# A change to a kernel

A Trainium2 kernel in raw Bass. Each change is traced through the code before it is run; then its result is given, and at the end why.

## The inputs

From the reference program:

~~~python
D_MODEL = 1024
BATCH = 1
SEQ = 512
DEPTH = 1
DEC_BATCH = 8
DEC_SEQ = 8
PAST_LEN = 4096
PAGE_SIZE = 128
D_MIX = D_MODEL
D_HGRN = D_MIX // 2
HGRN_HEADS = 4
HGRN_DK = D_HGRN // HGRN_HEADS
HGRN_DV = D_HGRN // HGRN_HEADS
HGRN_CHUNK = 32
D_SSM = D_MIX - D_HGRN
SSM_GROUP = 16
SSM_GROUPS = D_SSM // SSM_GROUP
SSM_STATE = 64
D_IN = 4 * D_HGRN + D_SSM
MOE_GROUPS = 4
MOE_PER_GROUP = 8
MOE_TOP_K = 2
D_EXPERT = D_MODEL // 4
EPS = 1e-6
DT_MIN = 1e-3
DT_MAX = 1e-1
MAX_REAL = -1e-4
kernel_name = 'hybrid_hgrn2_s5_hmoe_step'
~~~

## The kernel

This version passes the check below. Parts that the changes do not touch are left out, as marked.

~~~python
from contextlib import ExitStack
import concourse.bass as bass
from concourse import mybir
F32 = mybir.dt.float32
U32 = mybir.dt.uint32
I32 = mybir.dt.int32
ALU = mybir.AluOpType
ACT = mybir.ActivationFunctionType
AX = mybir.AxisListType.X
PI = 3.141592653589793
def decoder_step(nc, a, o):
    P = 128
    D = a["x_prompt"].shape[2]
    TP = a["x_prompt"].shape[1]
    NB, TS = a["x_sample"].shape[0], a["x_sample"].shape[1]
    NS = NB * TS
    NT = TP + NS
    PT = TP // P
    TILES = PT + 1
    ROWS = [P] * PT + [NS]
    C9 = 1 + NB
    KC = D // P
    H = a["state_hgrn"].shape[2]
    DH = H * P
    CH = 32
    NCH = TP // CH
    G, NP = a["ssm_a_re"].shape[1:]
    GH = a["ssm_d"].shape[2]
    NPAIR = G // 2
    SF = G * GH // P
    L = 4
# ... lines 32 to 35 left out
    E = NG * NE
    DE = a["moe_w_gate"].shape[4]
    EPS = 1e-6
    CAP = P // 2
    PAIRS = E // 2
    with ExitStack() as ctx:
        def sem(name):
            return ctx.enter_context(nc.semaphore(name))
        SLOT = KC * 512
# ... lines 45 to 52 left out
        def at(off, n, rows=P):
            return sb[0:rows, off:off + n]
# ... lines 55 to 59 left out
        EXT = 4 * SLOT
        MIXT = take(KC * NT)
        mixT = v2(MIXT, KC, NT)
        MAIN = take(0)
# ... lines 64 to 71 left out
        ident = at(take(P), P)
# ... lines 73 to 89 left out
        ss = at(take(8), 8)
        rs = at(take(8), 8)
# ... lines 92 to 94 left out
        OV = top[0]
# ... lines 96 to 108 left out
        before = maskP
# ... lines 110 to 113 left out
        flagf, flag = at(take(1), 1), at(take(1), 1)
        iota128 = at(take(P), P)
# ... lines 116 to 126 left out
        RT = {}
# ... lines 128 to 135 left out
        iota = at(take(E), E)
# ... lines 137 to 168 left out
        STATES = 5
        Sr = [v2(off, H, P) for off in (EXT + 2560, EXT + 3072, EXT + 3584, EXT + 7168, EXT + 7680)]
        mtok = [at(EXT + 4096 + 512 * k, DH) for k in range(2)]
        TMP = EXT + 5120
        lf = [at(MIXT + NT * h, NT) for h in range(H)]
        cum, d2, Ex, Kh = [[at(off + NT * k, NT) for off in (TMP, EXT + 2560)] for k in range(4)]
        S0 = [v3(off, 4, H, P) for off in (TMP, OV)]
# ... lines 176 to 179 left out
        y2 = v2(HT, SF, NT)
        sqy = v2(HT + 2304, SF, NT)
        rsy = at(G_ + D, NT)
        x = v2(MAIN, TILES, D)
        acc = v2(MAIN + TILES * D, TILES, D)
        g1b = v2(MAIN + TILES * D + 2 * D, 2, D)
        g2b = v2(MAIN + 2 * TILES * D, 2, D)
        sfb = v2(MAIN + 2 * TILES * D + 2 * D, 2, D)
        cfb = v2(MAIN + 2 * TILES * D + 4 * D, 2, D)
        xn2 = [at(MAIN + TILES * D + D * k, D) for k in range(2)]
        gffn = at(MAIN + TILES * D + 4 * D, D)
        B2b, A2b = sfb, cfb
        XG = MAIN + TILES * D
        xg = [at(off, D) for off in (XG, XG + D, MIXT + 2 * D, MIXT + 3 * D)]
# ... lines 194 to 200 stand in the diff
        rh = [v3(TB + TILES * PAIRS * (2 + 3 * k), TILES, 3, PAIRS) for k in range(2)]
        gidx, sidx, wtab = (at(TB + 8 * TILES * PAIRS + PAIRS * k, PAIRS) for k in range(3))
        LG = NG + E
        lgT = at(MAIN + TILES * D + 2 * D, NT, LG)
        hot = [[at(MAIN + TILES * D + 2 * D + 640 + P * (TILES * k + t), P) for t in range(TILES)] for k in range(2)]
# ... lines 206 to 208 left out
        assert 2 * TILES * D + 6 * D <= HT + KC * NT - MAIN
        banks = ctx.enter_context(nc.psum_tensor("ps", [P, 8 * 512], F32))
        HALF = NT // 2
        ps = [banks[:, 512 * k:512 * (k + 1)] for k in range(8)]
        W = [banks[:, 1024:3072].rearrange("p (q n) -> p q n", q=4)[:, :, NC * k:NC * (k + 1)] for k in range(2)]
# ... lines 214 to 231 left out
        HOME = [0, 1, 2, 3, 0, 1, 2, 3, 0, 1, 2, 0, 2, 0, 2, 3, 0, 2, 3, 0, 2, 3, 1, 0]
# ... lines 233 to 238 left out
        fin_in = [sem(f"y_rows_in{t}") for t in range(TILES)]
# ... lines 240 to 244 left out
        def both(b):
            return banks[:, 512 * b:512 * (b + 2)].rearrange("p (k n) -> p k n", k=2)[:, :, 0:HALF]
        S = {n: sem(n) for n in (
            "lgT_mm", "lgT_out", "xr_last_in", "gated", "identity", "b_used", "fin_stored", "bc_g2", "q_ready", "cmask", "oml", "s5_ca", "s5_K", "s5_Kout", "s5_y", "ada_stored", "bc_g1", "bc_h2", "bc_fin",
            "c_in", "prm_in", "x_in", "bc_in", "small_in", "const", "const_step",
            "ada_mm", "ada_piece", "ada_out", "csig", "cact", "ssq", "ms", "rms", "xn_ready",
            "tr_h", "h_dve", "h_act", "mod1", "act_step", "dve_step",
            "prm_exp", "prm_dve", "bc_tr", "bc_out", "proj_mm", "proj_act", "proj_dve",
            "s5_mat", "s5_tr", "s5_trout", "s5_W", "s5_X", "s5_Y", "s5_Yout", "s5_gin", "s5_g",
# ... lines 254 to 265 stand in the diff
            if n < 8:
                return S["proj_mm"], (4, 8, 12, 17)[n - 4]
            if n == 9:
# ... lines 269 to 272 left out
        ada_dram = nc.dram_tensor("conditioning_rows", [8, 1, D], F32, kind="Internal").ap()
        ada_tok = nc.dram_tensor("conditioning_of_tokens", [8, NB, TS, D], F32, kind="Internal").ap()
        h2_dram = nc.dram_tensor("h2_rows", [NT, D], F32, kind="Internal").ap()
        y_dram = nc.dram_tensor("y_rows", [2 * NT, D], F32, kind="Internal").ap()
        NOWHERE = 4096
        block = ctx.enter_context(nc.Block())
        def store_rows(eng, v, done):
            q = 32 * (v % 4)
            eng.dma_start(ada_dram[v], rows8[q:q + 1, v // 4, :]).then_inc(done, 16)
            eng.dma_start(ada_tok[v], sb[q + 1:q + C9, ROWS8 + D * (v // 4):ROWS8 + D * (v // 4 + 1)].unsqueeze(1)
                          .to_broadcast([NB, TS, D])).then_inc(done, 16)
        def token_rows(eng, v, dst, done):
            eng.dma_start(dst[:, 0, :], ada_dram[v].to_broadcast([P, D])).then_inc(done, 16)
            eng.dma_start(dst[0:NS, 1, :], ada_tok[v].rearrange("b t d -> (b t) d")).then_inc(done, 16)
# ... lines 287 to 295 left out
        def _(sp):
# ... lines 297 to 299 left out
            def pair_piece(e0, k):
                for b in range(2):
                    for u, src in enumerate((gsrc, usrc) if k % 3 < 2 else (dsrc,)):
                        src = src[bass.ds(e0 + b, 1)].rearrange("o p n -> (o p) n")
                        if k % 3 < 2:
                            src = src[:, SLOT // 4 * (k % 3):SLOT // 4 * (k % 3 + 1)]
                            dst = slot[k][:, SLOT // 4 * (2 * b + u):SLOT // 4 * (2 * b + u + 1)]
                        else:
                            dst = slot[k][:, SLOT // 2 * b:SLOT // 2 * (b + 1)]
                        sp.dma_start(dst, src).then_inc(landed[k], 16)
            sp.dma_start(c9[0:1, :], a["c_prompt"]).then_inc(S["c_in"], 16)
            sp.dma_start(sb[1:C9, C9IN:C9IN + D], a["c_sample"]).then_inc(S["c_in"], 16)
            for n in range(N0):
                if n == 1:
                    sp.wait_ge(S["prm_in"], 16 * 12)
                if n >= 4:
                    sp.wait_ge(*used_up(before_in_slot[n][-1]))
                if n == GLU_PIECE:
                    dst = slot[HOME[n]][:, 0:4 * DH].rearrange("p (c n) -> p c n", c=4)
                    src = a["ssm_w_glu"][0].rearrange("(c p) n -> p c n", p=P)
                else:
                    src = pieces[n]
                    dst = slot[HOME[n]].rearrange("p (c n) -> p c n", c=src.shape[1])
                sp.dma_start(dst, src).then_inc(landed[HOME[n]], 16)
                if n == 1:
# ... lines 325 to 333 stand in the diff
            for k in (2, 3, 0, 1):
                sp.wait_ge(*used_up(last_in_slot[k]))
                pair_piece(2 * (k // 3), k)
            sp.wait_ge(S["ada_out"], 20)
            for v in (6, 7):
                store_rows(sp, v, S["fin_stored"])
            sp.wait_ge(S["fin_stored"], 16 * 4)
            sp.wait_ge(S["xn2_ready"], TILES)
            token_rows(sp, 6, sfb, S["bc_fin"])
            token_rows(sp, 7, cfb, S["bc_fin"])
            sp.wait_ge(S["flag"], 1)
            dense = sp.value_load(flag[0:1, :].bitcast(I32), min_val=0, max_val=1)
            with sp.If(dense > 0):
                with sp.Fori(1, E // 4) as i:
                    for k in range(6):
                        used = i * 4 * TILES + 2 * TILES * (k // 3 - 1)
                        if k % 3 == 2:
                            sp.wait_ge(S["y_mm"], used)
                        else:
                            sp.wait_ge(S["gu_mm"], used)
                        pair_piece(i * 4 + 2 * (k // 3), k)
            with sp.Else():
                for n in range(2, PAIRS):
                    k0 = 3 * (n % 2)
                    sp.wait_ge(S["gu_half"], n - 1)
                    pair_piece(2 * n, k0)
                    sp.wait_ge(S["gu_mm"], n - 1)
# ... lines 361 to 371 stand in the diff
            def step(ins):
# ... lines 373 to 384 stand in the diff
                                    pattern=[[CH, P // CH], [1, CH]], channel_multiplier=-1))
            step(pool.affine_select(out=mp, in_=mp, compare_op=ALU.is_ge, fill=0.0, base=0,
                                    pattern=[[-CH, P // CH], [0, CH]], channel_multiplier=1))
            step(pool.memset(maskS, 1.0))
            ms = maskS.rearrange("p (j t) -> p j t", t=TS)
            step(pool.affine_select(out=ms, in_=ms, compare_op=ALU.is_ge, fill=0.0, base=0,
                                    pattern=[[TS, NB], [1, TS]], channel_multiplier=-1))
            step(pool.affine_select(out=ms, in_=ms, compare_op=ALU.is_ge, fill=0.0, base=0,
# ... lines 393 to 396 left out
            pool.affine_select(out=seqm, in_=seqm, compare_op=ALU.is_ge, fill=0.0, base=TS - 1,
                               pattern=[[TS, NB]], channel_multiplier=-1).then_inc(S["const"], 1)
            for k, name in enumerate(("ssm_c_re", "ssm_c_im")):
                src = a[name][0].rearrange("(r g) h p -> r h g p", g=2)
                for half in range(2):
                    for g in range(2):
                        pool.dma_start(crow[:, 2 * k + half, g * NP:(g + 1) * NP],
                                       src[8 * half:8 * half + 8, :, g, :]).then_inc(S["bc_in"], 16)
            for k, name in enumerate(("state_ssm_re", "state_ssm_im")):
                pool.dma_start(xrow[:, k, :], a[name][0].rearrange("b (r g) p -> (b r) (g p)", g=2)).then_inc(S["bc_in"], 16)
            pool.dma_start(ghg, a["hgrn_norm"].to_broadcast([P, DH])).then_inc(S["small_in"], 16)
            pool.dma_start(brt[:, 0:NG], a["moe_b_group"].to_broadcast([P, NG])).then_inc(S["small_in"], 16)
            pool.dma_start(brt[:, NG:], a["moe_b_router"].rearrange("l g e -> l (g e)").to_broadcast([P, E])).then_inc(S["small_in"], 16)
# ... lines 410 to 412 left out
            pool.memset(cmask[:, TP:NT:TS], 0.0).then_inc(S["cmask"], 1)
# ... lines 414 to 422 left out
            for h in range(H):
# ... lines 424 to 426 left out
                ins.then_inc(S["s0_scaled"], 1)
            pool.wait_ge(S["late_in"], 16 * (2 + NG))
            step(pool.iota(iota_i.bitcast(mybir.dt.int32), pattern=[[1, E]], base=0, channel_multiplier=0))
            pool.tensor_copy(iota, iota_i.bitcast(mybir.dt.int32)).then_inc(S["iota"], 1)
# ... lines 431 to 433 left out
            ins.then_inc(S["iota"], 1)
            rki = rk.rearrange("p t e -> p (t e)").bitcast(I32)
            for k in range(2):
                step(pool.iota(rki[:, 0:TILES], pattern=[[P, TILES]], base=NT * k - NOWHERE, channel_multiplier=1))
                step(pool.tensor_copy(tokn[k], rki[:, 0:TILES]))
            step(pool.iota(rki[:, 0:E].rearrange("p (n b) -> p n b", b=2), pattern=[[0, PAIRS], [CAP, 2]], base=0, channel_multiplier=0))
            step(pool.tensor_copy(odd64, rki[:, 0:E]))
            step(pool.iota(rki[:, 0:P], pattern=[[1, P]], base=0, channel_multiplier=0))
            pool.tensor_copy(iota128, rki[:, 0:P]).then_inc(S["iota"], 1)
            pool.wait_ge(S["sc_mask"], TILES)
            step(pool.memset(before, 1.0))
            pool.affine_select(out=before, in_=before, compare_op=ALU.is_gt, fill=0.0, base=0,
                               pattern=[[1, P]], channel_multiplier=-1).then_inc(S["before"], 1)
# ... lines 447 to 453 stand in the diff
            pool.wait_ge(S["flag"], 1)
            dense = pool.value_load(flag[0:1, :].bitcast(I32), min_val=0, max_val=1)
            with pool.If(dense > 0):
                pool.wait_ge(S["xg_init"], 1)
            with pool.Else():
                def at_rows(t_ap):
                    return bass.IndirectOffsetOnAxis(ap=t_ap.bitcast(U32), axis=0)
                def gather(n_):
                    pool.indirect_dma_start(out=xg[n_ % DEEP], out_offset=None, in_=h2_dram,
                                            in_offset=at_rows(gidx[:, n_:n_ + 1]), bounds_check=NT - 1,
                                            oob_is_err=False).then_inc(S[f"xg{n_ % DEEP}"], 16)
                pool.wait_ge(S["tabs"], 1)
# ... lines 466 to 472 stand in the diff
                    pool.wait_ge(S["yb_act"], p_ + 1)
# ... lines 474 to 479 stand in the diff
            def step(ins):
                n[0] += 1
                ins.then_inc(S["act_step"], 1)
# ... lines 483 to 513 left out
            act.activation(par[3], par[1], ACT.Exp, scale=float(L)).then_inc(S["prm_exp"], 1)
# ... lines 515 to 523 left out
                    r = 32 * (v % 4)
                    act.copy(rows8[r:r + C9, v // 4, h * 512:(h + 1) * 512], bank[32 * q:32 * q + C9, :])\
                       .then_inc(S["ada_out"], 1)
            def ada_col(v):
# ... lines 528 to 534 stand in the diff
                act.wait_ge(S["ssq"], t + 1)
            act.wait_ge(S["ms"], 1)
            act.activation(rs[:, 0:TILES], ss[:, 0:TILES], ACT.Sqrt).then_inc(S["rms"], 1)
# ... lines 538 to 541 left out
            for t in range(PT):
                act.wait_ge(S["tr_h"], 2 * t + 2)
                bank = ps[3 + 2 * (t % 2)].rearrange("p (c t) -> p c t", c=4)
                for c in range(4):
                    ins = act.activation(hT[:, 4 + c, t * P:(t + 1) * P], bank[:, c, :], ACT.Identity,
                                         bias=adaT[:, 0, 4 + c, 0:1], scale=A1[:, 4 + c, 0:1])
                ins.then_inc(S["h_act"], 1)
            def proj_cols(unit):
# ... lines 550 to 554 left out
                else:
                    dst = (fT, qT)[unit // 4 - 1][:, unit % 4]
# ... lines 557 to 562 left out
            def proj_rows(unit):
# ... lines 564 to 566 left out
                act.activation((V if unit < 17 else Gt)[0:r, t, :], ps[unit_banks(unit)][0:r, :],
                               ACT.Copy if unit < 17 else ACT.Sigmoid).then_inc(S["proj_act"], 1)
# ... lines 569 to 588 left out
            for r in range(SF):
# ... lines 590 to 605 left out
                act.activation(at(tq[1], NT), at(tq[0], NT), ACT.Sigmoid, scale=1.5957691216057308).then_inc(S["s5_g"], 1)
# ... lines 607 to 613 left out
            for k in range(2):
                act.dma_start(o[("ssm_re_sample", "ssm_im_sample")[k]][0].rearrange("b (r g) p -> (b r) (g p)", g=2),
                              at(FINS + 256 * k, P)).then_inc(S["written"], 16)
                act.dma_start(o[("ssm_re_prompt", "ssm_im_prompt")[k]][0, 0].rearrange("(r g) p -> r (g p)", g=2),
                              at(FINS + 256 * k + P, P, NPAIR)).then_inc(S["written"], 16)
            act.wait_ge(S["s5_y"], 1)
            act.wait_ge(S["oml"], 1)
            for h in range(H):
                act.activation(lf[h], fT[:, h, :], ACT.Ln, scale=oml[:, h:h + 1], bias=lb[:, h:h + 1]).then_inc(S["lf"], 1)
            def exponents(h):
# ... lines 624 to 626 left out
                act.activation(d2[k], d2[k], ACT.Exp, scale=-1.0).then_inc(S["e_ready"], 1)
# ... lines 628 to 630 left out
                act.activation(lf[h], lf[h], ACT.Exp, scale=-1.0).then_inc(S["e_ready"], 1)
            def keys_out(h):
                act.wait_ge(S["kh_tr"], h + 1)
                act.copy(KhT[:, 0:PT, h * P:(h + 1) * P], ps[2][:, :].rearrange("p (t n) -> p t n", t=PT))
                act.copy(KhT[0:NS, PT, h * P:(h + 1) * P], ps[3][0:NS, 0:P]).then_inc(S["kh_out"], 1)
# ... lines 636 to 650 left out
            def load_s0(half):
                act.dma_start(S0[half].rearrange("k b h v -> k (b h) v"),
                              a["state_hgrn"][0, 4 * half:4 * half + 4].rearrange("b h k v -> k (b h) v"))\
                   .then_inc(S["s0_in"], 16)
            load_s0(0)
            load_s0(1)
            def squares(i):
# ... lines 658 to 667 left out
                act.activation(rs[0:r, k:k + H], ss[0:r, k:k + H], ACT.Sqrt).then_inc(S["o_rms"], 1)
            def mixed(i):
                t = ORDER[i]
                r = ROWS[t]
# ... lines 672 to 674 left out
            act.wait_ge(S["written"], 64)
# ... lines 676 to 678 left out
            mixed(1)
            squares(2)
            mixed(2)
# ... lines 682 to 695 stand in the diff
                act.dma_start(wrt[:, g], a["moe_w_router"][0, g].rearrange("(p c) e -> p c e", c=KC)).then_inc(S["late_in"], 16)
            def load_x(t):
                src = a["x_prompt"][0, t * P:(t + 1) * P, :] if t < PT else a["x_sample"].rearrange("b t d -> (b t) d")
                act.dma_start(x[0:ROWS[t], t, :], src).then_inc(S["xr_in" if t < PT else "xr_last_in"], 16)
# ... lines 700 to 702 left out
            for t in range(PT):
                load_x(t)
            act.dma_start(gffn, a["norm_ffn"].to_broadcast([P, D])).then_inc(S["bc_h2"], 16)
# ... lines 706 to 710 left out
            act.activation(rsy, rsy, ACT.Sqrt).then_inc(S["glu_rt"], 1)
# ... lines 712 to 716 left out
            for t in range(TILES):
# ... lines 718 to 722 left out
                act.activation(rs[0:r, t:t + 1], ss[0:r, t:t + 1], ACT.Sqrt).then_inc(S["x2_rt"], 1)
# ... lines 724 to 732 left out
            act.copy(lgT[:, TP:NT], ps[1][0:LG, 0:NS]).then_inc(S["lgT_out"], 1)
            act.wait_ge(S["rt_exp"], 1)
            for t in range(TILES):
                step(act.activation(RT["ge"][:, t, :], RT["gl"][:, t, 0:NG], ACT.Exp, bias=RT["ngm"][:, t:t + 1],
                                    accum_out=RT["gs"][:, t:t + 1]))
# ... lines 738 to 758 left out
            with act.Else():
                def turned(n_):
                    act.wait_ge(S["xt_mm"], 2 * n_ + 2)
                    act.copy(xT[n_ % 2][:, 4:KC, :].rearrange("p c t -> p (c t)"), ps[1][:, :]).then_inc(S["xt_act"], 1)
# ... lines 763 to 766 left out
                gates(0)
                turned(1)
                act.wait_ge(S["tabs"], 3)
# ... lines 770 to 799 stand in the diff
            n = [0]
            def link(ins):
                n[0] += 1
                ins.then_inc(S["dve_step"], 1)
                dve.wait_ge(S["dve_step"], n[0])
            def tt(out, x0, x1, op):
                return dve.tensor_tensor(out, x0, x1, op)
# ... lines 807 to 861 left out
            dve.wait_ge(S["ssq"], TILES)
            dve.tensor_scalar(ss[:, 0:TILES], ss[:, 0:TILES], 1.0 / D, EPS, ALU.mult, ALU.add).then_inc(S["ms"], 1)
            dve.wait_ge(S["rms"], 1)
            link(dve.reciprocal(rs[:, 0:TILES], rs[:, 0:TILES]))
            for t in range(TILES):
                r = ROWS[t]
                dve.tensor_scalar(xin[0:r, t, :], xin[0:r, t, :], rs[0:r, t:t + 1], None, ALU.mult).then_inc(S["xn_ready"], 1)
# ... lines 869 to 935 left out
            dve.wait_ge(S["const"], 1)
# ... lines 937 to 940 left out
            def s5_out_matrices(r):
# ... lines 942 to 944 left out
                p_ = [Pw[k][:, :, sl].rearrange("p j r -> p r j").unsqueeze(3).to_broadcast([P, 4, L + 1, GH]) for k in range(2)]
# ... lines 946 to 954 left out
            def s5_in_matrices(r):
# ... lines 956 to 958 left out
                p_ = [PwR[k][:, :, sl].unsqueeze(3).to_broadcast([P, L, 4, GH]) for k in range(2)]
# ... lines 960 to 976 left out
            for r in range(SF):
# ... lines 978 to 989 left out
                dve.scalar_tensor_tensor(out=Kd[:, 0, :], in0=ident, scalar=prm[:, 64 + r:65 + r], in1=Kd[:, 0, :],
                                         op0=ALU.mult, op1=ALU.add).then_inc(S["s5_D"], 1)
# ... lines 992 to 1026 left out
                tt(at(tq[0], NT), at(tq[0], NT), ybl, ALU.mult).then_inc(S["s5_gin"], 1)
# ... lines 1028 to 1037 left out
            def sums(h):
# ... lines 1039 to 1041 left out
                for c0, c1, w in ((0, TP, CH), (TP, NT, TS)):
                    cv, v1, v2_ = (z[:, c0:c1].rearrange("p (c t) -> p c t", t=w) for z in (cum[k], lf[h], d2[k]))
                    shape = [P, (c1 - c0) // w, w]
                    tt(v1, cv, cv[:, :, w // 2 - 1:w // 2].to_broadcast(shape), ALU.subtract)
                    ins = tt(v2_, cv, cv[:, :, w - 1:w].to_broadcast(shape), ALU.subtract)
# ... lines 1047 to 1052 stand in the diff
                    dve.wait_ge(S["kh_tr"], h - 1)
                link(dve.tensor_scalar(Kh[k], fT[:, h, :], noml[:, h:h + 1], oml[:, h:h + 1], ALU.mult, ALU.add))
                dve.wait_ge(S["e_ready"], 4 * (h + 1))
                dve.tensor_copy(dl[:, h, :], Ex[k][:, CH - 1:TP:CH])
                dve.tensor_copy(dls[:, h, :], Ex[k][:, TP + TS - 1:NT:TS])
# ... lines 1058 to 1077 left out
            def mean_o(i):
                r, k = ROWS[ORDER[i]], 4 * (i % 2)
                dve.wait_ge(S["o_sq"], i + 1)
                dve.tensor_scalar(ss[0:r, k:k + H], ss[0:r, k:k + H], 1.0 / P, EPS, ALU.mult, ALU.add).then_inc(S["o_ms"], 1)
# ... lines 1082 to 1108 left out
            def sample_operands():
# ... lines 1110 to 1115 left out
                ins.then_inc(S["vm_ready"], 1)
            def sample_states():
                for h in range(H):
                    dve.wait_ge(S["us_mm"], h + 1)
                    dve.wait_ge(S["s0_scaled"], h + 1)
# ... lines 1121 to 1123 left out
                    ins.then_inc(S["s0_new"], 1)
# ... lines 1125 to 1164 left out
            dve.wait_ge(S["late_in"], 16 * (2 + NG))
            dve.wait_ge(S["xr_in"], 16 * PT)
# ... lines 1167 to 1171 left out
            for t in range(TILES):
                r, kind = ROWS[t], int(t == PT)
# ... lines 1174 to 1178 left out
                for j in range(2):
                    js = slice(512 * j, 512 * j + 512)
# ... lines 1181 to 1191 left out
                dve.tensor_scalar(ss[0:r, t:t + 1], ss[0:r, t:t + 1], 1.0 / D, EPS, ALU.mult, ALU.add).then_inc(S["x2_ms"], 1)
# ... lines 1193 to 1196 left out
                tt(tmp, tmp, B2b[0:r, kind, :], ALU.add).then_inc(S["xn2_ready"], 1)
# ... lines 1198 to 1201 left out
            dve.wait_ge(S["lg_mm"], 1)
            dve.wait_ge(S["iota"], 2)
# ... lines 1204 to 1221 left out
            for g in range(NG):
                dst = RT["sel"] if g == 0 else RT["st"]
# ... lines 1224 to 1247 left out
            dve.wait_ge(S["SM_ready"], PT)
# ... lines 1249 to 1254 left out
            dve.wait_ge(S["iota"], 3)
# ... lines 1256 to 1266 left out
            for t in range(TILES):
                r = ROWS[t]
                ins = tt(rk[0:r, t, :], ps[1][0:r, E * t:E * (t + 1)], odd64[0:r, :], ALU.add)
            link(ins)
            link(dve.tensor_reduce(flagf, cntf, AX, ALU.max))
            dve.tensor_scalar(flag.bitcast(I32), flagf, float(CAP), None, ALU.is_gt).then_inc(S["flag"], 1)
            for k in range(2):
                link(tt(SM, (comb, cb2)[k], rk, ALU.mult))
                link(dve.tensor_reduce(pos[k], SM, AX, ALU.add))
                for t in range(TILES):
                    dve.tensor_scalar(hot[k][t], iota128, pos[k][:, t:t + 1], None, ALU.is_equal).then_inc(S["hot"], 1)
            dve.wait_ge(S["tab_mm"], 1)
# ... lines 1279 to 1284 stand in the diff
                dve.wait_ge(S["bc_g2"], 32)
                dve.scalar_tensor_tensor(out=cfb[:, 0, :], in0=cfb[:, 0, :], scalar=1.0, in1=gfin, op0=ALU.add, op1=ALU.mult)
                dve.scalar_tensor_tensor(out=cfb[0:NS, 1, :], in0=cfb[0:NS, 1, :], scalar=1.0, in1=gfin[0:NS, :],
                                         op0=ALU.add, op1=ALU.mult).then_inc(S["mod3"], 1)
                dve.wait_ge(S["mod3"], 1)
            dve.wait_ge(S["fin_stored"], 64)
            dve.wait_ge(S["ada_stored"], 128)
            def gate2(t):
                r, kind = ROWS[t], int(t == PT)
                tt(acc[0:r, t, :], acc[0:r, t, :], g2b[0:r, kind, :], ALU.mult).then_inc(S["gated"], 1)
                dve.wait_ge(S["gated"], t + 1)
                tt(x[0:r, t, :], x[0:r, t, :], acc[0:r, t, :], ALU.add).then_inc(S["x3"], 1)
            dense = dve.value_load(flag[0:1, :].bitcast(I32), min_val=0, max_val=1)
            with dve.If(dense > 0):
                dve.wait_ge(h2_sem[0], 16 * 3)
                dve.wait_ge(h2_sem[1], 16 * 2)
                dve.wait_ge(S["xg_init"], 1)
# ... lines 1302 to 1305 left out
                tt(cb2, cb2, RT["w1"].unsqueeze(2).to_broadcast([P, TILES, E]), ALU.mult).then_inc(S["acc_zero"], 1)
# ... lines 1307 to 1309 left out
                with dve.Fori(0, E // 4) as i:
                    base = i * (4 * TILES)
                    def act_unit(k):
# ... lines 1313 to 1316 left out
                        tt(aa[k % 2][0:r, :], ps[k % 2][0:r, DE:], aa[k % 2][0:r, :], ALU.mult).then_inc(S["act_ready"], 1)
                    act_unit(0)
                    for k in range(4 * TILES):
                        t, r = k % TILES, ROWS[k % TILES]
                        if k + 1 < 4 * TILES:
                            act_unit(k + 1)
                        dve.wait_ge(S["y_mm"], base + (k + 1))
                        w = comb[0:r, t, :][:, bass.ds(i * 4 + k // TILES, 1)]
                        for j in range(2):
                            js = slice(512 * j, 512 * j + 512)
                            ins = dve.scalar_tensor_tensor(out=acc[0:r, t, js], in0=ps[4 + 2 * (k % 2) + j][0:r, :], scalar=w,
                                                           in1=acc[0:r, t, js], op0=ALU.mult, op1=ALU.add)
                        ins.then_inc(S["y_acc"], 1)
                dve.wait_ge(S["y_acc"], E * TILES)
                final_gains()
# ... lines 1332 to 1337 stand in the diff
                def acts(n_):
                    dve.wait_ge(S["g_sig"], n_ + 1)
                    tt(aa[n_ % 2], ps[2 + n_ % 2][:, 0:DE], sg[n_ % 2], ALU.mult).then_inc(S["gs_mul"], 1)
                    dve.wait_ge(S["gs_mul"], n_ + 1)
                    tt(aa[n_ % 2], ps[2 + n_ % 2][:, DE:], aa[n_ % 2], ALU.mult).then_inc(S["act_ready"], 1)
                turned(0)
                acts(0)
# ... lines 1345 to 1373 stand in the diff
            def mm(out, lhsT, rhs, start, stop):
                return pe.matmul(out, lhsT, rhs, start=start, stop=stop, skip_group_check=True)
            ada_n = [0]
# ... lines 1377 to 1385 left out
            pe.wait_ge(S["identity"], 1)
# ... lines 1387 to 1393 left out
            pe.transpose(bank[:, 0:PARAMS], prow, ident[0:PARAMS, 0:PARAMS]).then_inc(S["ada_mm"], 1)
# ... lines 1395 to 1445 left out
            pe.wait_ge(S["h_act"], PT)
# ... lines 1447 to 1484 left out
            for k in range(2):
                pe.transpose(ps[7][:, P * k:P * (k + 1)], xrow[:, k, :], ident).then_inc(S["bc_tr"], 1)
# ... lines 1487 to 1581 left out
            def state_inputs(t):
                for h in range(H):
                    hs = slice(P * h, P * (h + 1))
                    for j in range(4):
                        js = slice(32 * j, 32 * j + 32)
# ... lines 1587 to 1705 left out
            for t in range(TILES):
                if t + 1 < TILES:
                    out_proj(t + 1)
                if t == PT:
# ... lines 1710 to 1713 left out
                    pe.wait_ge(S["h2_act"], PT)
# ... lines 1715 to 1727 left out
            ins.then_inc(S["lg_mm"], 1)
            def ranks():
                pe.wait_ge(S["before"], 1)
                for t in range(TILES + 1):
                    r = ROWS[t] if t < TILES else P
                    out = ps[1][0:r, E * t:E * (t + 1)]
                    pe.wait_ge(S["SM_ready"], max(1, min(t, PT)))
# ... lines 1735 to 1742 left out
            for k in range(2):
                for t in range(TILES):
                    r = ROWS[t]
                    pe.wait_ge(S["hot"], TILES * k + t + 1)
# ... lines 1747 to 1757 left out
            with pe.If(dense > 0):
                with pe.Fori(0, E // 4) as i:
                    base = i * (4 * TILES)
                    def gate_up(k):
# ... lines 1762 to 1767 left out
                        if k >= 2:
                            pe.wait_ge(S["act_ready"], base + (k - 1))
# ... lines 1770 to 1774 left out
                    for k in range(4 * TILES):
# ... lines 1776 to 1779 left out
                        pe.wait_ge(S["act_ready"], base + (k + 1))
# ... lines 1781 to 1794 left out
                        ins.then_inc(S["y_mm"], 1)
            with pe.Else():
                def turn(n_):
                    pe.wait_ge(S[f"xg{n_ % DEEP}"], 16 * (n_ // DEEP + 1))
                    if n_ >= 1:
                        pe.wait_ge(S["xt_dve"], n_)
                        pe.wait_ge(S["xt_act"], n_)
                    turn_tile(0, xg[n_ % DEEP], (ps[0], ps[1]), S["xt_mm"])
                def gate_up(n_):
                    k0 = 3 * (n_ % 2)
                    pe.wait_ge(S["xt_dve"], n_ + 1)
                    pe.wait_ge(S["xt_act"], n_ + 1)
                    if n_ >= 2:
                        pe.wait_ge(S["act_ready"], n_ - 1)
# ... lines 1809 to 1820 left out
                def turn_act(n_):
                    pe.wait_ge(S["act_ready"], n_ + 1)
# ... lines 1823 to 1827 left out
                def down(n_):
                    s = 3 * (n_ % 2) + 2
                    pe.wait_ge(landed[s], landed_at(s, n_ // 2 + 1))
                    pe.wait_ge(S["at_out"], n_ + 1)
                    if n_ >= 1:
                        pe.wait_ge(S["yb_act"], n_)
                        pe.wait_ge(S["yb_dve"], n_)
                    w = slot[s].rearrange("p (e c n) -> p e c n", e=2, c=2)
                    for j in range(2):
                        for f in range(2):
                            for b in range(2):
                                rows_b = slice(CAP * b, CAP * (b + 1))
# ... lines 1840 to 1855 stand in the diff
def kernel(**inputs):
    import numpy as _np
    import concourse.bacc as _bacc
# ... lines 1859 to 1862 left out
    for name, value in inputs.items():
        value = _np.ascontiguousarray(value)
        arrays[f"in_{name}"] = value
        a[name] = nc.dram_tensor(f"in_{name}", value.shape, _mybir.dt.from_np(value.dtype), kind="ExternalInput").ap()
    for name, shape in _OUTS:
        o[name] = nc.dram_tensor(f"out_{name}", shape, _mybir.dt.float32, kind="ExternalOutput").ap()
# ... lines 1869 to 1871 left out
~~~

## The check

Each version is built for the chip and then run in the instruction-level simulator with its race detector on. The run must end, and the outputs must be finite and agree with the reference within bounds. A version can fail by a data race, a semaphore race, a deadlock, NaN or inf, wrong values, a read of memory that it has not written, or a refusal by the build. The simulator fills memory that was never written with NaN and refuses most reads of bytes that still belong to an earlier tile.

## Change 1, to the kernel above

~~~diff
--- before.py
+++ after.py
@@ -194,7 +194,10 @@
         DEEP = len(xg)
         xT = [v2(XG + 2 * D + D * k, KC, P) for k in range(2)]
         yb = [at(MIXT + D * k, D) for k in range(2)]
-        y1 = [at(D * t, D) for t in range(TILES)]
+        ya = [at(D * t, D) for t in range(TILES)]
+        y1 = [at(D * (TILES + t), D) for t in range(TILES)]
+        ybg, which = xg[0], xg[1]
+        zero = at(EXT + 7040, 512)
         h2T = mixT
         TB = XG + 4 * D
         ph = [v2(TB + TILES * PAIRS * k, TILES, PAIRS) for k in range(2)]
@@ -254,12 +257,12 @@
             "s5_fintr", "s5_finout",
             "lf", "cum_ready", "e_ready", "hprep", "kh_tr", "kh_out",
             "sc_mm", "sc_mask", "o_mm", "u_mm", "s_upd", "o_sq", "o_ms", "o_rms", "o_norm", "mix_tr", "mix_out",
-            "s0_in", "vm_ready", "s0_new", "s0_out", "us_mm", "s0_scaled", "hs_out", "mod3", "ss_init", "s5_D", "iota", "late_in",
+            "s0_in", "vm_ready", "s0_new", "states_out", "us_mm", "s0_scaled", "mod3", "s5_D", "iota", "late_in",
             "glu_mm", "glu_sig", "glu_sq", "glu_ss", "glu_rt", "glu_mix",
             "xr_in", "wo_mm", "wo_t", "x2", "x2_sq", "x2_ms", "x2_rt", "xn2_ready", "tr2", "h2_dve", "h2_act",
             "lg_mm", "rt_exp", "rt_exp2", "acc_zero",
             "gu_mm", "g_sig", "act_ready", "at_mm", "at_out", "y_mm", "y_acc", "gs_mul", "flag", "hot", "tab_mm", "tabs", "gu_half", "lg_read", "rank_mm", "SM_ready", "before", "xg0", "xg1", "xt_mm", "xt_act", "xt_dve", "xg2", "xg3", "ys0", "ys1", "yb_act", "yb_dve", "comb2", "xg_init",
-            "x3", "y_ready", "written")}
+            "x3", "y_ready", "y_pool", "normed", "y_zero", "written")}
         def used_up(n):
             if n < 4:
                 return S["ada_piece"], n + 1
@@ -325,9 +328,13 @@
                     for t in range(TILES):
                         src = a["x_prompt"][0, t * P:(t + 1) * P, :] if t < PT else a["x_sample"].rearrange("b t d -> (b t) d")
                         sp.dma_start(xin[0:ROWS[t], t, :], src).then_inc(S["x_in"], 16)
+                if n == 10:
+                    sp.wait_ge(S["const"], 1)
+                    for j in range(2):
+                        sp.dma_start(y_dram[:, 512 * j:512 * j + 512].rearrange("(k p) n -> p k n", p=P),
+                                     zero.unsqueeze(1).to_broadcast([P, 2 * NT // P, 512])).then_inc(S["y_zero"], 16)
                 if n == GLU_PIECE + 2:
-                    sp.wait_ge(S["hs_out"], 16)
-                    sp.wait_ge(S["s0_out"], 32)
+                    sp.wait_ge(S["states_out"], 48)
                     sp.wait_ge(S["mix_tr"], TILES)
                     pair_piece(2, 4)
                     pair_piece(2, 5)
@@ -361,11 +368,15 @@
                     pair_piece(2 * n, k0 + 1)
                     sp.wait_ge(S["y_mm"], n - 1)
                     pair_piece(2 * n, k0 + 2)
-                for k in range(2):
-                    sp.wait_ge(S[f"ys{k}"], 16 * (PAIRS // 2))
+                sp.wait_ge(S["y_mm"], PAIRS - 1)
+                sp.wait_ge(S["ys0"], 16 * (PAIRS // 2))
+                sp.wait_ge(S["ys1"], 16 * (PAIRS // 2 - 1))
                 for t in range(TILES):
                     r = ROWS[t]
-                    sp.dma_start(acc[0:r, t, :], y_dram[P * t:P * t + r, :]).then_inc(fin_in[t], 16)
+                    sp.dma_start(ya[t][0:r, :], y_dram[P * t:P * t + r, :]).then_inc(fin_in[t], 16)
+                    sp.dma_start(y1[t][0:r, :], y_dram[NT + P * t:NT + P * t + r, :]).then_inc(fin_in[t], 16)
+            sp.wait_ge(S["y_ready"], 1)
+            sp.dma_start(o["y_prompt"][0, P * (PT - 1):P * PT, :], x[:, PT - 1, :]).then_inc(S["written"], 16)
         @block.gpsimd
         def _(pool):
             n = [0]
@@ -373,12 +384,13 @@
                 n[0] += 1
                 ins.then_inc(S["const_step"], 1)
                 pool.wait_ge(S["const_step"], n[0])
-            pool.memset(ss, 1.0).then_inc(S["ss_init"], 1)
+            pool.memset(ss, 1.0)
             step(pool.memset(ident, 0.0))
             pool.affine_select(out=ident, in_=ident, compare_op=ALU.not_equal, fill=1.0, base=0,
                                pattern=[[-1, P]], channel_multiplier=1).then_inc(S["identity"], 1)
             pool.wait_ge(S["identity"], 1)
             step(pool.memset(ones, 1.0))
+            pool.memset(zero, 0.0)
             step(pool.memset(maskP, 1.0))
             mp = maskP.rearrange("p (j t) -> p j t", t=CH)
             step(pool.affine_select(out=mp, in_=mp, compare_op=ALU.is_ge, fill=0.0, base=0,
@@ -447,7 +459,8 @@
             pool.wait_ge(S["tr2"], 2 * TILES)
             pool.wait_ge(h2_sem[0], 16 * 3)
             pool.wait_ge(h2_sem[1], 16 * 2)
-            for k in range(2):
+            pool.wait_ge(S["lg_mm"], 1)
+            for k in (0, 1, 3):
                 ins = pool.memset(xg[k], 0.0)
             ins.then_inc(S["xg_init"], 1)
             pool.wait_ge(S["xg_init"], 1)
@@ -466,7 +479,8 @@
                 for n_ in range(DEEP):
                     gather(n_)
                 pool.wait_ge(S["tabs"], 2)
-                for p_ in range(PAIRS):
+                pool.wait_ge(S["y_zero"], 32)
+                for p_ in range(PAIRS - 1):
                     if p_ + DEEP < PAIRS:
                         pool.wait_ge(S["xt_mm"], 2 * p_ + 2)
                         gather(p_ + DEEP)
@@ -474,6 +488,13 @@
                     pool.wait_ge(S["yb_dve"], p_ + 1)
                     pool.indirect_dma_start(out=y_dram, out_offset=at_rows(sidx[:, p_:p_ + 1]), in_=yb[p_ % 2], in_offset=None,
                                             bounds_check=2 * NT - 1, oob_is_err=False).then_inc(S[f"ys{p_ % 2}"], 16)
+                for t in range(TILES):
+                    r = ROWS[t]
+                    pool.wait_ge(fin_in[t], 32)
+                    pool.tensor_tensor(ya[t][0:r, :], ya[t][0:r, :], y1[t][0:r, :], ALU.add).then_inc(S["comb2"], 1)
+            for t in range(PT - 1):
+                pool.wait_ge(S["normed"], t + 1)
+                pool.tensor_tensor(x[:, t, :], x[:, t, :], sfb[:, 0, :], ALU.add).then_inc(S["y_pool"], 1)
         @block.scalar
         def _(act):
             n = [0]
@@ -528,7 +549,7 @@
                 bank = ada_wait()
                 act.copy(adaT[:, v], bank[:, 0:KC * C9].rearrange("p (c r) -> p c r", c=KC)).then_inc(S["ada_out"], 1)
             act.wait_ge(S["x_in"], 16 * TILES)
-            act.wait_ge(S["ss_init"], 1)
+            act.wait_ge(S["identity"], 1)
             for t in range(TILES):
                 act.activation(junk[0:ROWS[t], :], xin[0:ROWS[t], t, :], ACT.Square,
                                accum_out=ss[0:ROWS[t], t:t + 1]).then_inc(S["ssq"], 1)
@@ -682,14 +703,14 @@
             act.wait_ge(S["s0_new"], H)
             for half in range(2):
                 act.dma_start(o["hgrn_sample"][0, 4 * half:4 * half + 4].rearrange("b h k v -> k (b h) v"),
-                              S0[half].rearrange("k b h v -> k (b h) v")).then_inc(S["s0_out"], 16)
+                              S0[half].rearrange("k b h v -> k (b h) v")).then_inc(S["states_out"], 16)
             squares(3)
             mixed(3)
             act.wait_ge(S["s_upd"], NCH)
-            act.dma_start(o["hgrn_prompt"][0, 0].rearrange("h k v -> k h v"), Sr[NCH % STATES]).then_inc(S["hs_out"], 16)
+            act.dma_start(o["hgrn_prompt"][0, 0].rearrange("h k v -> k h v"), Sr[NCH % STATES]).then_inc(S["states_out"], 16)
             squares(4)
             mixed(4)
-            act.wait_ge(S["s0_out"], 32)
+            act.wait_ge(S["states_out"], 48)
             act.dma_start(gfin, a["norm_final"].unsqueeze(0).to_broadcast([P, D])).then_inc(S["late_in"], 16)
             act.dma_start(wgrp, a["moe_w_group"][0].rearrange("(p c) g -> p c g", c=KC)).then_inc(S["late_in"], 16)
             for g in range(NG):
@@ -770,30 +791,32 @@
                 for p_ in range(PAIRS):
                     act.wait_ge(S["at_mm"], p_ + 1)
                     act.copy(aT[p_ % 2].rearrange("p c t -> p (c t)"), ps[4 + p_ % 2][:, 0:2 * P]).then_inc(S["at_out"], 1)
+                    act.wait_ge(S["y_mm"], p_ + 1)
+                    if p_ >= 2:
+                        act.wait_ge(S[f"ys{p_ % 2}"], 16 * (p_ // 2))
+                    ins = act.activation(yb[p_ % 2][:, 0:512], ps[6][:, :], ACT.Copy, scale=wtab[:, p_:p_ + 1])
+                    if p_ == PAIRS - 1:
+                        ins = act.activation(yb[p_ % 2][:, 512:], ps[7][:, :], ACT.Copy, scale=wtab[:, p_:p_ + 1])
+                    ins.then_inc(S["yb_act"], 1)
                     if p_ + 1 < PAIRS:
                         gates(p_ + 1)
                     if p_ + 2 < PAIRS:
                         turned(p_ + 2)
-                    act.wait_ge(S["y_mm"], p_ + 1)
-                    if p_ >= 2:
-                        act.wait_ge(S[f"ys{p_ % 2}"], 16 * (p_ // 2))
-                    act.activation(yb[p_ % 2][:, 0:512], ps[6][:, :], ACT.Copy, scale=wtab[:, p_:p_ + 1]).then_inc(S["yb_act"], 1)
-                for k in range(2):
-                    act.wait_ge(S[f"ys{k}"], 16 * (PAIRS // 2))
-                for t in range(TILES):
-                    r = ROWS[t]
-                    act.dma_start(y1[t][0:r, :], y_dram[NT + P * t:NT + P * t + r, :]).then_inc(fin_in[t], 16)
             for t in range(TILES):
                 act.wait_ge(S["x3"], t + 1)
                 r = ROWS[t]
-                act.activation(acc[0:r, t, :], x[0:r, t, :], ACT.Square, accum_out=ss[0:r, t:t + 1])\
+                act.activation(ya[t][0:r, :], x[0:r, t, :], ACT.Square, accum_out=ss[0:r, t:t + 1])\
                    .then_inc(S["ssq"], 1)
-            act.wait_ge(S["ms"], 2)
-            act.activation(rs[:, 0:TILES], ss[:, 0:TILES], ACT.Sqrt).then_inc(S["rms"], 1)
-            for t in range(TILES):
-                act.wait_ge(S["y_ready"], t + 1)
-                dst = o["y_prompt"][0, t * P:(t + 1) * P, :] if t < PT else o["y_sample"].rearrange("b t d -> (b t) d")
-                act.dma_start(dst, x[0:ROWS[t], t, :]).then_inc(S["written"], 16)
+                if t == 2:
+                    act.wait_ge(S["ms"], 2)
+                    act.activation(rs[:, 0:3], ss[:, 0:3], ACT.Sqrt).then_inc(S["rms"], 1)
+            act.wait_ge(S["ms"], 3)
+            act.activation(rs[:, 3:TILES], ss[:, 3:TILES], ACT.Sqrt).then_inc(S["rms"], 1)
+            for t in range(PT - 1):
+                act.wait_ge(S["y_pool"], t + 1)
+                act.dma_start(o["y_prompt"][0, t * P:(t + 1) * P, :], x[:, t, :]).then_inc(S["written"], 16)
+            act.wait_ge(S["y_ready"], 2)
+            act.dma_start(o["y_sample"].rearrange("b t d -> (b t) d"), x[0:NS, PT, :]).then_inc(S["written"], 16)
             act.wait_ge(S["written"], 16 * (4 + TILES))
         @block.vector
         def _(dve):
@@ -1047,6 +1070,8 @@
                 ins.then_inc(S["cum_ready"], 1)
             def products(h):
                 k = h % 2
+                if h == 0:
+                    dve.wait_ge(S["y_zero"], 32)
                 if h == 1:
                     dve.wait_ge(S["written"], 64)
                 if h >= 2:
@@ -1279,6 +1304,7 @@
             for v_, dst in enumerate((gidx, sidx)):
                 dve.tensor_scalar(dst.bitcast(U32), ps[5][:, PAIRS * v_:PAIRS * (v_ + 1)], float(NOWHERE), None, ALU.add)\
                     .then_inc(S["tabs"], 1)
+            dve.tensor_scalar(flagf, ps[5][:, PAIRS - 1:PAIRS], float(NOWHERE), None, ALU.add)
             dve.tensor_copy(wtab, ps[5][:, 2 * PAIRS:3 * PAIRS]).then_inc(S["tabs"], 1)
             def final_gains():
                 dve.wait_ge(S["bc_fin"], 64)
@@ -1332,6 +1358,11 @@
                 for t in range(TILES):
                     gate2(t)
             with dve.Else():
+                def pair_of_banks(t):
+                    return banks[:, 1024 * t:1024 * (t + 1)].rearrange("p (k n) -> p k n", k=2)
+                def gated_rows(t):
+                    dve.wait_ge(S["comb2"], t + 1)
+                    link(tt(ya[t], ya[t], g2b[:, 0, :], ALU.mult))
                 def turned(n_):
                     dve.wait_ge(S["xt_mm"], 2 * n_ + 1)
                     dve.tensor_copy(xT[n_ % 2][:, 0:4, :].rearrange("p c t -> p (c t)"), ps[0][:, :]).then_inc(S["xt_dve"], 1)
@@ -1345,29 +1376,59 @@
                 turned(1)
                 dve.wait_ge(S["tabs"], 3)
                 for p_ in range(PAIRS):
+                    dve.wait_ge(S["y_mm"], p_ + 1)
+                    if p_ >= 2:
+                        dve.wait_ge(S[f"ys{p_ % 2}"], 16 * (p_ // 2))
+                    if p_ < PAIRS - 1:
+                        ins = dve.tensor_scalar(yb[p_ % 2][:, 512:], ps[7][:, :], wtab[:, p_:p_ + 1], None, ALU.mult)
+                    else:
+                        for j in range(2):
+                            js = slice(512 * j, 512 * j + 512)
+                            ins = dve.scalar_tensor_tensor(out=ybg[:, js], in0=ps[6 + j][:, :], scalar=wtab[:, p_:p_ + 1],
+                                                           in1=g2b[:, 0, js], op0=ALU.mult, op1=ALU.mult)
+                    ins.then_inc(S["yb_dve"], 1)
                     if p_ + 1 < PAIRS:
                         acts(p_ + 1)
                     if p_ + 2 < PAIRS:
                         turned(p_ + 2)
-                    dve.wait_ge(S["y_mm"], p_ + 1)
-                    if p_ >= 2:
-                        dve.wait_ge(S[f"ys{p_ % 2}"], 16 * (p_ // 2))
-                    dve.tensor_scalar(yb[p_ % 2][:, 512:], ps[7][:, :], wtab[:, p_:p_ + 1], None, ALU.mult).then_inc(S["yb_dve"], 1)
-                final_gains()
-                for t in range(TILES):
-                    r = ROWS[t]
-                    dve.wait_ge(fin_in[t], 32)
-                    tt(acc[0:r, t, :], acc[0:r, t, :], y1[t][0:r, :], ALU.add).then_inc(S["comb2"], 1)
-                    dve.wait_ge(S["comb2"], t + 1)
-                    gate2(t)
+                    if p_ == PAIRS - 3:
+                        final_gains()
+                        dve.wait_ge(S["xt_mm"], 2 * (PAIRS - 2))
+                        for t in range(TILES):
+                            r = ROWS[t]
+                            ins = dve.tensor_scalar(which[:, P * t:P * t + r], iota128[:, 0:r], float(P * t), flagf[:, 0:1],
+                                                    ALU.add, ALU.is_equal)
+                        ins.then_inc(S["hot"], 1)
+                    if p_ == PAIRS - 2:
+                        gated_rows(0)
+                        gated_rows(1)
+                for t in range(PT):
+                    if t + 2 < PT:
+                        gated_rows(t + 2)
+                    dve.wait_ge(S["y_mm"], PAIRS + t + 1)
+                    tt(x[:, t, :].rearrange("p (k n) -> p k n", k=2), pair_of_banks(t), ya[t].rearrange("p (k n) -> p k n", k=2), ALU.add)\
+                        .then_inc(S["x3"], 1)
+                dve.wait_ge(S["y_mm"], PAIRS + TILES)
+                link(tt(ya[PT][0:NS, :].rearrange("p (k n) -> p k n", k=2), pair_of_banks(0)[0:NS],
+                        g2b[0:NS, 1, :].rearrange("p (k n) -> p k n", k=2), ALU.mult))
+                tt(x[0:NS, PT, :], x[0:NS, PT, :], ya[PT][0:NS, :], ALU.add).then_inc(S["x3"], 1)
+            def scaled(t):
+                r, kind = ROWS[t], int(t == PT)
+                return dve.scalar_tensor_tensor(out=x[0:r, t, :], in0=x[0:r, t, :], scalar=rs[0:r, t:t + 1],
+                                                in1=cfb[0:r, kind, :], op0=ALU.mult, op1=ALU.mult)
+            dve.wait_ge(S["ssq"], TILES + 3)
+            dve.tensor_scalar(ss[:, 0:3], ss[:, 0:3], 1.0 / D, EPS, ALU.mult, ALU.add).then_inc(S["ms"], 1)
+            dve.wait_ge(S["rms"], 2)
+            link(dve.reciprocal(rs[:, 0:3], rs[:, 0:3]))
+            for t in range(PT - 1):
+                scaled(t).then_inc(S["normed"], 1)
             dve.wait_ge(S["ssq"], 2 * TILES)
-            dve.tensor_scalar(ss[:, 0:TILES], ss[:, 0:TILES], 1.0 / D, EPS, ALU.mult, ALU.add).then_inc(S["ms"], 1)
-            dve.wait_ge(S["rms"], 2)
-            link(dve.reciprocal(rs[:, 0:TILES], rs[:, 0:TILES]))
-            for t in range(TILES):
+            dve.tensor_scalar(ss[:, 3:TILES], ss[:, 3:TILES], 1.0 / D, EPS, ALU.mult, ALU.add).then_inc(S["ms"], 1)
+            dve.wait_ge(S["rms"], 3)
+            link(dve.reciprocal(rs[:, 3:TILES], rs[:, 3:TILES]))
+            for t in range(PT - 1, TILES):
                 r, kind = ROWS[t], int(t == PT)
-                link(dve.scalar_tensor_tensor(out=x[0:r, t, :], in0=x[0:r, t, :], scalar=rs[0:r, t:t + 1],
-                                              in1=cfb[0:r, kind, :], op0=ALU.mult, op1=ALU.mult))
+                link(scaled(t))
                 tt(x[0:r, t, :], x[0:r, t, :], sfb[0:r, kind, :], ALU.add).then_inc(S["y_ready"], 1)
         @block.tensor
         def _(pe):
@@ -1840,16 +1901,45 @@
                                 ins = mm(ps[6 + j][rows_b, :], aT[n_ % 2][:, f, rows_b], w[:, b, f, 512 * j:512 * j + 512],
                                          f == 0, f == 1)
                     ins.then_inc(S["y_mm"], 1)
+                def keep_x(t):
+                    if t == 0:
+                        pe.wait_ge(S["xt_dve"], PAIRS)
+                        pe.wait_ge(S["xt_act"], PAIRS)
+                    if t == 1:
+                        pe.wait_ge(S["act_ready"], PAIRS)
+                    for j in range(2):
+                        mm(ps[2 * t + j][:, :], ident, x[:, t, 512 * j:512 * j + 512], True, False)
                 turn(0)
                 gate_up(0)
                 turn(1)
                 for p_ in range(PAIRS):
+                    if p_ == PAIRS - 1:
+                        keep_x(0)
                     turn_act(p_)
+                    if p_ == PAIRS - 1:
+                        keep_x(1)
+                    down(p_)
                     if p_ + 1 < PAIRS:
                         gate_up(p_ + 1)
                     if p_ + 2 < PAIRS:
                         turn(p_ + 2)
-                    down(p_)
+                pe.wait_ge(S["hot"], 2 * TILES + 1)
+                for t in range(TILES):
+                    r = ROWS[t]
+                    if 2 <= t < PT:
+                        if t == PT - 1:
+                            pe.wait_ge(S["yb_act"], PAIRS)
+                        keep_x(t)
+                    if t == PT:
+                        pe.wait_ge(S["x3"], 1)
+                        pe.wait_ge(S["comb2"], TILES)
+                        for j in range(2):
+                            mm(ps[j][0:r, :], ident[0:r, 0:r], ya[t][0:r, 512 * j:512 * j + 512], True, False)
+                    pe.wait_ge(S["yb_dve"], PAIRS)
+                    for j in range(2):
+                        ins = mm(ps[2 * (t % PT) + j][0:r, :], which[:, P * t:P * t + r],
+                                 (ybg if t < PT else yb[(PAIRS - 1) % 2])[:, 512 * j:512 * j + 512], False, True)
+                    ins.then_inc(S["y_mm"], 1)
 _OUTS = [("y_prompt", (1, 512, 1024)), ("y_sample", (8, 8, 1024)), ("hgrn_prompt", (1, 1, 4, 128, 128)),
          ("ssm_re_prompt", (1, 1, 32, 64)), ("ssm_im_prompt", (1, 1, 32, 64)), ("hgrn_sample", (1, 8, 4, 128, 128)),
          ("ssm_re_sample", (1, 8, 32, 64)), ("ssm_im_sample", (1, 8, 32, 64))]
~~~

### Trace

1. Hunks in order.
 - Layout: `ya` at floats 0..5119, `y1` at 5120..10239; `ybg`, `which` alias `xg[0]`, `xg[1]`; `zero` at EXT+7040..7551.
 - Semaphores: `states_out`, `y_pool`, `normed`, `y_zero` in; `s0_out`, `hs_out`, `ss_init` out.
 - SP: zeroes `y_dram` at n==10; loads `ya` and `y1` after 15 pairs; stores prompt tile 3.
 - Pool: `zero` memset, `xg[3]` memset, 15 scatters, the two-row addition, bias on prompt tiles 0..2.
 - ACT: `identity` wait, state stores, pair loop reordered, split final norm.
 - DVE: `y_zero` wait, `flagf`, last pair, `which`, final sums, split norm.
 - PE: `down` before the next `gate_up`; `keep_x`; last pair added in PSUM, banks 0..7.

2. `zero`: who else holds EXT+7040..7551? With NT=576, `Kh[0]` is EXT+6848..7423, `S0[0]` ends at EXT+7167, and `Sr[3]` starts at EXT+7168. `products(0)` waits `y_zero` 32 before writing `Kh[0]`. The printed order places the later state work after that. Earlier users in omitted S5 lines cannot be checked. The memset precedes the instruction that increments `const`. Each Q7 core takes its share of instructions in sequence, and completion needs all eight cores, so SP's `const` wait covers it. The DMA writes 9 blocks of 128 rows (1152 = 2·576), two halves, 32 counts.

3. `ss`: does `identity` replace `ss_init`? `memset(ss)` precedes `step(memset(ident))` and the identity select in the same queue. The same per-core argument covers it. States: two `S0` stores plus one `Sr` store give 48, which both waits demand.

4. Slots: PAIRS=16, and pair n uses slots 0..2 when even, 3..5 when odd. `ya`/`y1` end at 10240 floats, inside slot 2 if slots 0..3 lie consecutively from zero (their definition is omitted). `y_mm >= 15` means pair 14 is through its down product, while pair 15 reads slots 3..5. `ys0` gets scatters 0,2,..14, 128 counts; `ys1` gets 1,3,..13, 112, exactly the new wait. Each `fin_in[t]` gets two loads and is awaited at 32.

5. Scatter and zero rows: Pool waits `y_zero` 32 before scatter 0. Rows belonging to pair 15 stay zero in DRAM, so `ya + y1` is finite. ACT at p=15 waits `ys1 >= 16*7`; scatter 13 supplies the seventh, so `yb[1]` is free.

6. Can the reordered pair loop deadlock? Trip 0: PE does `turn(0)`, `gate_up(0)`, `turn(1)`, `turn_act(0)`, `down(0)`. ACT copies `aT` before waiting `y_mm` 1, so `down(0)` is fed; then ACT and DVE release `yb` and proceed to pair 1. Middle trip p=7: `gate_up(8)` needs `xt_*` 9, supplied at the end of trip 6. SP's next down weights wait `y_mm n-1`, now earlier. Trip 14: DVE increments `yb_dve` to 15 and finishes `acts(15)` before `gated_rows(0)`. Pool can scatter 14, SP load, Pool add; none needs pair 15. The loop makes progress.

7. `flagf` and `which`: `flagf` takes gather column 15 plus 4096, after its earlier use for `flag`. DVE waits `tabs` 3, incremented by the following DVE instruction, before reading `flagf`. `which[p, 128t+i]` is one where 128t+i is slot p's token; an empty slot gives 4096 and no match. The overwritten `xg[1]` was last gathered for pair 13; `xt_mm >= 28` closes turn(13). `hot` goes 10 to 11, as PE waits. `xg[0]`'s last gather is 12, long consumed when `ybg` is written.

8. `final_gains` now runs at p=13. Its `bc_fin` loads come from SP before the branch, and `mod3` is local. The producer of `bc_g2` is omitted, but no printed producer lies after the pair loop. `g2b` is then ready for `gated_rows`.

9. PSUM of the tail. `keep_x(0)` enters banks 0,1 after `xt_dve`, `xt_act` 16; `keep_x(1)` enters 2,3 after `act_ready` 16; `keep_x(2)` enters 4,5 after `down(15)` waited `at_out` 16. `keep_x(3)` enters 6,7 after `yb_act` 16, with `yb_dve` 16 already awaited at t=0. Each group starts with True on its bank, and the addition uses False. The Trainium skill says the first matmul clears the bank's written bits over the quadrants it writes and the next adds where set; each bank holds one open group here. t=4 reuses 0,1 after `x3` 1, with 64 rows and `ident[0:64, 0:64]`.

10. At p=15, ACT reads `ps[6]`, `ps[7]` into `yb[1]`, and DVE reads both into `ybg`. Is anything between them? Both wait only `y_mm` 16, and nothing orders one against the other. The Trainium skill's PSUM page states that ScalarE and VectorE reads of one bank and quadrant at once raise a collision, reads against reads included. On silicon this is a real hazard. As a data race it is two reads with no write; the check names bank conflicts, but the text does not establish that its detector flags a read-read pair. This remains open.

11. Arithmetic: prompt rows become x + g2·(other pairs) + `which`ᵀ·(g2·pair 15). Sample rows form ya plus the unscaled `yb[1]` sum, then multiply by their own `g2b` row. Both match the old gate. DVE's 3-D sum has one PSUM input, two banks wide; GpSimd touches only SBUF. `gated_rows` is linked before its result is read, and the sample product is linked before the last add.

12. Final norm: `ssq` is 8 after three tiles, `ms` 2, `rms` 2; then `ssq` 10, `ms` 3, `rms` 3. ACT's wait at t=2 follows its third increment. Pool adds `sfb` after `normed`; `y_ready` 1 releases tile 3 on SP and 2 releases the sample. `written` totals 64 + 3·16 + 16 + 16 = 144 = 16·9.

13. `xg[3]` memset lies outside the branch and covers MIXT+3072..4095, inside `h2T`. `lg_mm` closes the router's read. The dense branch's matmul operands are omitted; if it reads `h2T`, it would be damaged. With 1152 assignments over 32 experts, the mean is 36 against CAP 64, so the sparse branch is likelier, though inputs are not printed.

14. Ranking: the unordered ACT/DVE reads of banks 6 and 7 come first, then the conditional damage to `h2T`. Ordinary ordering, counts and values close on the printed sparse path. The riskiest new write, `keep_x(3)` into 6,7, is closed by `pe.wait_ge(S["yb_act"], PAIRS)` with the earlier `yb_dve` wait. The forecast is a pass, with a bank-conflict report as the main alternative.

Verdict before the run: it passes the check (chance of passing: 62 in 100).

### Result

The version failed with a data race.

~~~text
PsumBankConflict: PSUM bank conflict (core 0): DVE READ(ps) and the earlier Activation READ(ps) both use PSUM bank 6, partitions 0-31, and nothing orders them: the earlier instruction is Activation instruction #316 and engine DVE is only synchronized with Activation instructions through #315.
Prior Instruction I-1426 : ACT Activation wait:S[ys1]>=112 out=[dt.float32@sb_set+25600:[[53200, 128], [1, 512]]] in=[dt.float32@ps_set+3072:[[4096, 128], [1, 512]], 0, dt.float32@sb_set+39087:[[53200, 128], [1, 1]], 0] func=ActivationFunctionType.Copy 
Current Instruction I-3080 : DVE TensorScalarPtr wait:S[ys1]>=112 out=[dt.float32@sb_set+34304:[[53200, 128], [1, 512]]] in=[dt.float32@ps_set+3072:[[4096, 128], [1, 512]], dt.float32@sb_set+39087:[[53200, 128], [1, 1]], dt.float32@sb_set+39424:[[53200, 128], [1, 512]]] op0=AluOpType.mult reverse0=False op1=AluOpType.mult reverse1=False apply_transpose=False is_tensor_scalar_addr=False is_scalar_tensor_tensor=True is_tensor_tensor_scan=False negate_second_output=False 
~~~

## Trying a fix

Step 10 found it. DVE's I-3080, the `ybg` product, and Activation's I-1426, the `yb[1]` copy, both read bank 6 after `y_mm` 16 and `ys1` 112; DVE is synchronized only through Activation #315, not #316. DVE must wait for `yb_act` 16, which also covers bank 7.

~~~diff
--- before.py
+++ after.py
@@ -1383,4 +1383,5 @@
                         ins = dve.tensor_scalar(yb[p_ % 2][:, 512:], ps[7][:, :], wtab[:, p_:p_ + 1], None, ALU.mult)
                     else:
+                        dve.wait_ge(S["yb_act"], PAIRS)
                         for j in range(2):
                             js = slice(512 * j, 512 * j + 512)
~~~

Activation's sixteenth `yb_act` increment sits on its second read, so both of its reads finish before DVE touches banks 6 and 7. Activation needs only `at_mm`, `y_mm` 16 and `ys1` 112 there, none of which waits for DVE's last product, so no cycle forms. No count changes. The remaining risk is a fault hidden later in the final sums or split norm, whose printed waits close; a pass is likely. Chance of passing: 87 in 100.

The patched version passed the check.

The run confirms that the wait closes the conflict, and the check reported no other fault on the path that it ran; the patched version was not run on a chip. It cures the fault but adds more order than needed: DVE's bank 6 read follows Activation's bank 7 read too, and all overlap of the two evacuations goes. "DVE must wait for `yb_act` 16" is too strong: Activation could wait for `yb_dve` 16 before its reads at p_ = 15.

## Why change 1 failed

Two engines may not use one PSUM bank and quadrant at once, and a wait that both share on the producing matmul does not order them. The rule comes from the message and the Trainium skill's PSUM page, ScalarE read with VectorE read included. Before the change, ACT read `ps[6]` and DVE read `ps[7]` for every pair. A chip would be harmed where the reads overlap: error 1004 and mostly wrong data.

The trace in hindsight. Step 10 found the pair and the skill's rule, then discounted it: "the text does not establish that its detector flags a read-read pair". Its phrase "the check names bank conflicts" has no support in the check as printed, which names data races and a race detector. Its "Both wait only `y_mm` 16" is also inexact: both engines wait for `ys1` 112 as well, a second shared wait that does not order them either. With reads against reads counted as a collision and nothing ordering the pair, a failure was the better forecast; step 14 ranked it first and still forecast a pass.

Step 13 raised the `xg[3]` memset outside the branch, which overlaps `h2T`. The patched version keeps that memset and passed, which does not settle the concern for the dense branch.

Step 6's claim of progress is about deadlock, and the bank conflict does not contradict it.

To carry over. When a change lets two engines use one PSUM bank and quadrant, look for a chain of waits that puts one access after the other, whether each reads or writes; a shared wait on the producing matmul does not order them, and read against read collides.
